# A change to a kernel

A Trainium2 kernel in raw Bass. Each change is traced through the code before it is run; then its result is given, and at the end why.

## The inputs

From the reference program:

~~~python
D_MODEL = 1024
BATCH = 1
SEQ = 512
DEPTH = 2
GRID_W = 64
NA_HEADS = 8
NA_HEAD_DIM = 64
NA_WIN_ROWS = 8
NA_WIN_COLS = 16
NA_W = NA_HEADS * NA_HEAD_DIM
RET_HEADS = 4
RET_QK_DIM = 128
RET_V_DIM = 256
RET_CHUNK = 128
RET_QK_W = RET_HEADS * RET_QK_DIM
RET_V_W = RET_HEADS * RET_V_DIM
ROPE_BASE = 10000.0
IN_SIZES = (NA_W, NA_W, NA_W, RET_QK_W, RET_QK_W, RET_V_W, RET_V_W, D_MODEL, D_MODEL)
IN_SPLITS = tuple(int(s) for s in np.cumsum(IN_SIZES)[:-1])
D_IN = int(sum(IN_SIZES))
D_FF = 2816
CONV_W = 3
PLE_DIM = 256
LN_EPS = 1e-5
GN_EPS = 1e-6
DEEPNORM_ALPHA = (2.0 * DEPTH) ** 0.25
DEEPNORM_BETA = (8.0 * DEPTH) ** -0.25
DEPTH_2 = 1
D_MIX = D_MODEL
D_POOL = D_MIX // 2
D_SSM = D_MIX - D_POOL
POOL_WINDOWS = (2, 4, 8, 16)
N_POOL_GROUPS = len(POOL_WINDOWS)
POOL_GROUP = D_POOL // N_POOL_GROUPS
SSM_GROUP = 16
N_SSM_GROUPS = D_SSM // SSM_GROUP
SSM_STATE = 64
D_FF_2 = -(-8 * D_MODEL // (3 * 256)) * 256
RMS_EPS = 1e-6
DT_MIN = 1e-3
DT_MAX = 1e-1
def setup_inputs(seed=0):
    out = dict(first_inputs(seed))
    for name, value in second_inputs(seed + 1).items():
        if name != "x":
            out[name + "_2"] = value
    return out
def setup_inputs(seed=0):
    import zlib
    import numpy as np
    out = dict(_drawn_inputs(seed))
    spreads = {}
    factors = {'na_rpb': 48.0,
     'ret_decay_b': 21.408,
     'w_branch_a': 5.518,
     'conv_b': 8.0,
     'norm_mix_2': 6.115,
     'pool_scale_2': 6.814,
     'lam_re_2': 64.0,
     'lam_im_2': 42.6,
     'log_dt_2': 43.52,
     'b_re_2': 60.344,
     'b_im_2': 60.392,
     'c_re_2': 59.288,
     'c_im_2': 59.08,
     'b_glu_2': 200.0,
     'norm_ffn_2': 16.581,
     'norm_final_2': 22.443,
     'ret_decay_f': 23.848,
     'ln1_b': 8.0,
     'ln2_b': 8.0}
    for name, (base, spread) in spreads.items():
        noise = np.random.default_rng([zlib.crc32(name.encode()), seed]).standard_normal(out[name].shape)
        drawn = base * np.exp(spread * noise) if base else spread * noise
        out[name] = __import__('jax').numpy.asarray(drawn.astype(out[name].dtype))
    for name, factor in factors.items():
        out[name] = (out[name] * factor).astype(out[name].dtype)
    return out
~~~

## The kernel

This version passes the check below. Parts that the changes do not touch are left out, as marked.

~~~python
import concourse.bass as bass
from concourse import mybir
from contextlib import ExitStack
F32 = mybir.dt.float32
F32R = mybir.dt.float32r
ALU = mybir.AluOpType
ACT = mybir.ActivationFunctionType
P = 128
T = 512
D = 1024
KT = D // P
DEPTH = 2
GRID_W, ROWS, WIN_ROWS, WIN_COLS = 64, 8, 8, 16
# ... lines 14 to 21 left out
ALPHA = (2.0 * DEPTH) ** 0.25
# ... lines 23 to 44 left out
MIX = DEPTH
# ... lines 46 to 60 left out
NORM_C, POOLS_C, SKIP_C, BGLU_C, HALF_C, QUART_C, INV_C = 0, 24, 28, 32, 36, 38, 42
MPAR = INV_C + SP_T * 16
# ... lines 63 to 73 left out
OUT_ORDER, OUT_EARLY = (0, 1, 6, 7, 2, 3, 4, 5), 6
# ... lines 75 to 80 left out
def build(nc, a, out):
    ctx = ExitStack()
    with ctx:
# ... lines 84 to 91 left out
        def sem(name):
            return ctx.enter_context(nc.semaphore(name))
# ... lines 94 to 103 left out
        pick = place("pick", [P, 4, P])
# ... lines 105 to 159 left out
        sq_out = [place(f"sq_out{i}", [P, T], offset=tmp_at + 2048 * i) for i in range(KT)]
# ... lines 161 to 167 left out
        rms_sb = place("rms_sb", [P, T], offset=z_sum_at)
# ... lines 169 to 173 left out
        mpar = place("mpar", [P, MPAR])
# ... lines 175 to 217 left out
        out_t = place("out_t", [P, KT, T], offset=xh_at)
        rstd_3 = place("rstd_3", [P, T], offset=xh_at + KT * T * 4)
# ... lines 220 to 231 left out
        U_BANK, S_BANK, T_BANK, Y_BANK, O_BANK = bank[0:2], bank[2:4], bank[4:6], bank[6], bank[7]
# ... lines 233 to 235 left out
        C_BANK, R_BANK, SHIFT_BANK = S_BANK[0], S_BANK[0], S_BANK[1]
        LN_SQ, LN_SHIFT = U_BANK[0][:, 0:P], S_BANK[1][:, 0:P]
# ... lines 238 to 270 left out
        sq_added, moments_done, shift_done = sem("early_square_added"), sem("ln_square_mean_done"), sem("late_mean_done")
        shift_sq, shift_kept, var_ready = sem("late_mean_squared"), sem("late_mean_kept"), sem("ln_variance")
        shift_spread, shifted = sem("late_mean_spread"), sem("ln_shifted")
        z_summed, sq_summed, square_mean = sem("z_summed"), sem("squares_summed"), sem("square_mean_done")
        squared = sem("squared")
        rstd_spread = sem("rstd_spread")
        lstd, lrstd, normed = sem("ln_std"), sem("ln_rstd"), sem("ln_normed")
        x_ready = sem("x_ready")
        p_in, p_hi_s, p_lo_s = sem("p_in"), sem("p_hi_done"), sem("p_lo_done")
        ple_term, zpre = sem("ple_term"), sem("z_pre_ready")
        conv_mid, conv_left = sem("conv_centre"), sem("conv_left")
        gelu_done, glu_done = sem("gelu_done"), sem("glu_done")
        g_hi_s, g_lo_s = sem("g_hi_done"), sem("g_lo_done")
        out_done = sem("out_done")
        c_in, b_in, wb_in, wp_in = sem("ssm_c_in"), sem("ssm_b_states_in"), sem("ssm_b_in"), sem("w_pool_in")
        lam_in, log_dt_in = sem("eigenvalues_in"), sem("log_dt_in")
        mpar_in = sem("mixer_small_params_in")
        prep, lam_step, powers_ready, c_ready = sem("ssm_prep_step"), sem("ssm_eigenvalue_step"), sem("ssm_phase_powers"), sem("ssm_c_powers")
        phase_c, phase_s = sem("phase_cosines"), sem("phase_sines")
        wb_step, wb_ready, wb_apart = sem("ssm_b_step"), sem("ssm_b_powers"), sem("ssm_b_apart")
# ... lines 291 to 296 stand in the diff
        state_re, state_im = sem("ssm_state_re"), sem("ssm_state_im")
        y_done, y_skip, y_gelu = sem("ssm_y_done"), sem("ssm_y_skip"), sem("ssm_y_gelu")
        yg_hi_s, yg_lo_s, y_ssm = sem("yg_hi"), sem("yg_lo"), sem("y_ssm")
        mix_hi_s, mix_lo_s = sem("mix_hi"), sem("mix_lo")
        silu_done, hidden_done = sem("silu_done"), sem("hidden_done")
        gu_hi, gu_lo = sem("hidden_hi"), sem("hidden_lo")
        rms_set = sem("rms_eps_set")
        dve_passed = sem("dve_passed")
        block = ctx.enter_context(nc.Block())
        def stand(eng, passed):
            eng.sem_inc(passed, 1)
        lam_steps = [0]
        def block_view(ap):
            return ap.rearrange("p (r b c) -> p b r c", r=ROWS, b=CB)
        def key_view(ap):
            return ap.rearrange("p (r b c) -> p b r c", r=ROWS, b=HB)
        def in_key_order(copy, dst, src, done):
            for n, (block, half) in enumerate(((0, 1), (1, 0), (1, 1), (2, 0))):
                part = src[:, :, block * P:(block + 1) * P].rearrange("p m (r h c) -> p m r h c", r=ROWS, h=2)[:, :, :, half, :]
                copy(dst[:, :, 64 * n:64 * n + 64].rearrange("p m (r c) -> p m r c", r=ROWS), part).then_inc(done, 1)
# ... lines 317 to 327 left out
        def free_before(L, r, i=0):
            return L * (LAYER_R // 2) + i + r // 2 + 1
        def after_result(L, r, i=0):
            return bank_free[r % 2], free_before(L, r, i) + 1
        @block.sync
        def _(sp):
            def load(s, u):
                src = a["w"][u] if isinstance(u, int) else a["w"][bass.ds(u, 1)].rearrange("s p n -> p (s n)")
                sp.dma_start(stage[s][:, :, :].rearrange("p t n -> p (t n)"), src).then_inc(landed[s], 16)
            def load_x(i, first, end):
                sp.dma_start(z[:, first:end, :], a["x"][:, first:end, :]).then_inc(x_in[i], 16)
# ... lines 339 to 344 left out
            sp.dma_start(delta[:, :], a["delta"]).then_inc(delta_in, 16)
            load(3, 3)
            for dst, src in ((ident, "ident"), (pick, "pick")):
                sp.dma_start(dst[:], a[src]).then_inc(pe_params_in, 16)
            sp.dma_start(masks_raw[0][:, :, :], a["masks"]).then_inc(masks_in, 16)
            sp.dma_start(rope[:, :, :], a["rope"]).then_inc(cos_sin_in, 16)
            sp.dma_start(dt[:, 0, :], a["log_dt"]).then_inc(log_dt_in, 16)
            sp.dma_start(mpar[:, :], a["mpar"]).then_inc(mpar_in, 16)
            for dst, src in ((lnp, "lnp"), (convp, "convp")):
                sp.dma_start(dst[:], a[src]).then_inc(params_in, 16)
            def load_halves(s, u, half):
                src = a["w"][u:u + 2][:, :, half * 4 * P:(half + 1) * 4 * P].rearrange("s p n -> p s n")
                sp.dma_start(stage[s][:, :, :].rearrange("p (s k) n -> p s (k n)", s=2), src).then_inc(landed[s], 16)
            mix_u = DEPTH * LAYER_U
            with sp.Fori(1, (mix_u + GLU_U0) // RING) as n:
                for s in range(RING):
                    sp.wait_ge(lo_done, n * RING + (s - RING + 1))
                    load(s, n * RING + s)
            for u in range(GLU_U0, GU_U0 + 2):
                s = u % RING
                sp.wait_ge(lo_done, mix_u + u - RING + 1)
                if u < MS_U0:
                    load(s, mix_u + STREAM_GLU + u - GLU_U0)
                elif u < MP_U0:
                    load_halves(s, mix_u + STREAM_OUT + 2 * (u - MS_U0), 1)
                elif u < GU_U0:
                    load_halves(s, mix_u + STREAM_OUT + 2 * (u - MP_U0), 0)
                else:
                    load(s, mix_u + u)
            with sp.Fori((mix_u + GU_U0 + 2) // RING, N_UNITS // RING) as n:
                for s in range(RING):
                    sp.wait_ge(lo_done, n * RING + (s - RING + 1))
                    load(s, n * RING + s)
            for first, end in ((0, 2), (2, 4), (4, 6), (6, 7), (7, 8)):
                sp.wait_ge(normed, MIX * 2 * KT + end)
                sp.dma_start(out[:, first:end, :], out_t[:, first:end, :]).then_inc(out_done, 16)
            sp.wait_ge(out_done, 16 * 5)
        @block.gpsimd
        def _(pool):
            def low_part(n, s):
                pool.wait_ge(hi_done, n * RING + (s + 1))
                pool.tensor_tensor(w_lo[s][:, :, :], stage[s][:, :, :], w_hi[s][:, :, :].bitcast(F32),
                                   ALU.subtract).then_inc(lo_done, 1)
            tt, ts = pool.tensor_tensor, pool.tensor_scalar
            lows = [0]
            def next_low():
                low_part(lows[0] // RING, lows[0] % RING)
                lows[0] += 1
            def step():
                lam_steps[0] += 1
                return lam_step, 1
            def settled():
                return lam_step, lam_steps[0]
            def two_ops(out, in0, scalar, in1, op0, op1):
                tmp = dt_tmp[:, :] if in0.shape[-1] == SP_T + ST else eig_tmp[:, 0:in0.shape[-1]]
                pool.wait_ge(*settled())
                ts(tmp, in0, scalar, None, op0).then_inc(*step())
# ... lines 402 to 556 left out
            def low_parts(first, end):
                for u in range(first, end):
# ... lines 559 to 566 left out
                    pool.wait_ge(summed, before + (k - 1))
                pool.tensor_tensor(total[:, :], tiles(0) if k == 1 else total[:, :], tiles(k), ALU.add).then_inc(summed, 1)
            def x_low(n, k):
                pool.wait_ge(x_hi, n * KT + (KT + k + 1))
                pool.wait_ge(x_ready, n * KT + (k + 1))
                tt(xl[:, k, :], z[:, k, :], xh[:, k, :].bitcast(F32), ALU.subtract).then_inc(x_lo, 1)
            z_tile = lambda k: z[:, k, :]
            for L in range(DEPTH):
                base = L * LAYER_U // RING
                if L:
                    for s in range(RING - 1):
                        low_part(base, s)
                    for k in range(KT):
                        x_low(2 * L - 1, k)
                    low_part(base, RING - 1)
                with pool.Fori(base + (1 if L else 8), base + OUT0 // RING + 1) as n:
                    for s in range(RING):
                        low_part(n, s)
                if L:
                    pool.wait_ge(moments_done, 2 * L)
# ... lines 587 to 592 stand in the diff
                down_round = DOWN0 // RING + 1
                first_round = OUT0 // RING + 3
                if L == 0:
                    lows[0] = first_round * RING
                    next_low()
                    growth_and_angle()
                    next_low()
                    exp_rest(x, turns, exp2[:, :], next_low)
                    exp_series(mag, x, p, exp2[:, :], next_low)
                    quarter_turns()
                    next_low()
                    series()
                    next_low()
                    turn()
                    next_low()
                    coefficients()
                    phase_powers(range(N_POW))
                    while lows[0] % RING:
                        next_low()
                    first_round = lows[0] // RING
# ... lines 613 to 643 left out
            def pooling(g):
# ... lines 645 to 660 left out
                tt(mean[:, 0:16], src[:, 0:16], mpar[:, INV_C + 16 * g:INV_C + 16 * g + 16], ALU.mult).then_inc(*pool_next())
# ... lines 662 to 674 left out
                pooling(g)
                mixer_low(10 + g)
            for u in range(10 + SP_T, GU_U0):
                mixer_low(u)
            sq_tile = lambda k: sq_2[k % 4][:, :]
            for k in range(1, KT - 1):
                if k % 2:
                    mixer_low(GU_U0 + k // 2)
                add_tile(rstd_2, sq_tile, k, sq_summed, 0, (squared, (MIX * 2 + 1) * KT + (k + 1)))
            for u in range(GU_U0 + 3, GU_U0 + 6):
                mixer_low(u)
            with pool.Fori(mixer_round + 6, mixer_round + (MDOWN_U0 + 10) // RING) as n:
                for s in range(RING):
                    low_part(n, s)
            sq_tile = lambda k: sq_3[k % 4][:, :]
            k = 1
            for u in range(MDOWN_U0 + 10, MIX_U):
                if k < KT - 1 and MDOWN_U0 + ((k + 1) * FT - 1) // UT + RING < u:
                    add_tile(rstd_3, sq_tile, k, sq_summed, KT - 2, (squared, (MIX * 2 + 2) * KT + (k + 1)))
                    k += 1
                low_part(mixer_round + u // RING, u % RING)
            for k in range(k, KT - 1):
                add_tile(rstd_3, sq_tile, k, sq_summed, KT - 2, (squared, (MIX * 2 + 2) * KT + (k + 1)))
        @block.tensor
        def _(pe):
            def passes(dst, lhs, rhs, start, stop, swapped=False):
                for n, (i, j) in enumerate(((0, 0), (0, 1), (1, 0))):
                    mm = pe.matmul(dst, lhs[i], rhs[j], start=start and n == 0, stop=stop and n == 2)
                return mm
            def take_unit(L, u, i=0):
                pe.wait_ge(lo_done, L * LAYER_U + i + u + 1)
            def take_bank(L, r, i=0):
                pe.wait_ge(bank_free[r % 2], free_before(L, r, i))
                return U_BANK[r % 2]
            def wt(u, k):
                s = u % RING
                return w_hi[s][:, k, :], w_lo[s][:, k, :]
            def feature_unit(L, u, r, rhs, ui=0, ri=0, inside=lambda k: None):
                take_unit(L, u, ui)
                dst = take_bank(L, r, ri)
                for k in range(KT):
                    inside(k)
                    mm = passes(dst[:, :], wt(u, k), rhs(k), k == 0, k == KT - 1)
                mm.then_inc(unit_used, 1)
            def x_parts(k):
                return xh[:, k, :], xl[:, k, :]
# ... lines 721 to 725 left out
            def first_units(L, u, r, x_done, ui=0, ri=0, parts=x_parts, inside=lambda k: None, steps=range(2, KT + 2)):
                dst = [U_BANK[(r + i) % 2][:, :] for i in range(2)]
                for k in range(KT + 4):
                    inside(k)
                    second = [c for c in range(KT) if steps[c] == k]
                    for i, low, c in ((0, False, k), (0, True, k - 1), (1, False, second[0] if second else -1), (1, True, k - 4)):
# ... lines 732 to 759 left out
            def attention(L, t):
                it = L * 4 + t
                ui, ri = t * 12, t * 6
                def take_score(n):
# ... lines 764 to 767 left out
                    return S_BANK[n % 2]
# ... lines 769 to 885 left out
            def ln_moment(dst, tile, first=False, last=False):
                for i in range(4):
                    mm = pe.matmul(dst[32 * i:32 * i + 32, :], mean_w[:, 0:32], tile[:, i * P:(i + 1) * P], start=first, stop=last)
                return mm
            def ln_spread(dst, rows, ready, done):
                pe.wait_ge(*ready)
                for i in range(4):
                    mm = pe.matmul(dst[:, i * P:(i + 1) * P], pick[:, i, :], rows, start=True, stop=True)
                mm.then_inc(done, 1)
            def spread_shift(n):
                ln_spread(SHIFT_BANK, rstd[:, P:2 * P], (shift_kept, n + 1), shift_spread)
            def spread_scale(n):
                ln_spread(R_BANK, rstd[:, 0:P], (lrstd, n + 1), rstd_spread)
            def square_sum(tile, first, last):
                for i in range(4):
                    mm = pe.matmul(S_BANK[1][32 * i:32 * i + 32, 0:P], mean_w[:, 0:32], tile[:, i * P:(i + 1) * P], start=first, stop=last)
                return mm
            def mean_square(n, total, last):
                i = n - MIX * 2 - 1
                pe.wait_ge(sq_summed, i * (KT - 2) + (KT - 2))
                square_sum(total, True, False)
                pe.wait_ge(squared, n * KT + KT)
                square_sum(last, False, True).then_inc(square_mean, 1)
            def spread(n, rs):
                pe.wait_ge(lrstd, n + 1)
                for i in range(4):
                    mm = pe.matmul(S_BANK[0][:, i * P:(i + 1) * P], pick[:, i, :], rs[:, 0:P], start=True, stop=True)
                mm.then_inc(rstd_spread, 1)
            def square_term(n, k, squares):
                pe.wait_ge(squared, n * KT + (k + 1))
                mm = square_sum(squares[k % len(squares)], k == 0, k == KT - 1)
                if k == KT - 1:
                    mm.then_inc(square_mean, 1)
            def variance(n, squares):
                for k in range(KT):
                    square_term(n, k, squares)
            def out_proj(L):
                def merged_parts(k):
                    pe.wait_ge(merged_lo, L * 8 + (k + 1))
                    return merged_p[:, k, :], merged_p[:, 8 + k, :]
                n = 2 * L
                squares = [k for k in OUT_ORDER if k < KT - 1]
                def mean_inside(k):
                    if k == 5:
                        early_mean(n, L * LN_ADDS + OUT_EARLY - 1)
# ... lines 931 to 939 stand in the diff
                def product(m):
                    for k in range(PLE_T):
                        mm = passes(PLE_BANK[m][:, :], wt(PLE0, PLE_T * m + k), (p_hi[:, k, :], p_lo[:, k, :]), k == 0, k == PLE_T - 1)
                    mm.then_inc(unit_used if m == 3 else mid_done, 1)
                for c in range(4, KT - 1):
                    pe.wait_ge(squared, n * KT + (c + 1))
                    ln_moment(LN_SQ, sq_out[squares[c]])
                pe.wait_ge(centred, n * KT + (OUT_ORDER.index(6) + 1))
                ln_moment(LN_SHIFT, z[:, 6, :], first=True)
                pe.wait_ge(*after_result(L, OUT_R0 + KT - 1))
                ln_moment(LN_SHIFT, z[:, 7, :], last=True).then_inc(shift_done, 1)
                pe.wait_ge(squared, n * KT + KT)
                ln_moment(LN_SQ, sq_out[7], last=True).then_inc(moments_done, 1)
                pe.wait_ge(p_lo_s, L + 1)
                take_unit(L, PLE0)
                product(0)
                spread_shift(n)
                spread_scale(n)
                for m in range(1, 4):
                    product(m)
# ... lines 960 to 991 left out
            def down_layer(L):
# ... lines 993 to 1003 left out
                ln_moment(LN_SQ, z_sum, first=True)
                pe.wait_ge(*after_result(L, DOWN_R0 + KT - 1))
                ln_moment(LN_SHIFT, z[:, 7, :], first=True, last=True).then_inc(shift_done, 1)
                pe.wait_ge(squared, n * KT + KT)
                ln_moment(LN_SQ, sq[0], last=True).then_inc(moments_done, 1)
# ... lines 1009 to 1016 left out
            def mixer():
                n0 = MIX * 2
# ... lines 1019 to 1084 left out
                for k in range(KT + 1):
                    if k < KT:
                        pe.wait_ge(x_hi, n0 * KT + (k + 1))
                        for u in range(3):
                            high_passes(dst[u][:, :], wt(MIN_U0 + u, k), xm_parts(k), k == 0)
                    if k:
                        pe.wait_ge(x_lo, n0 * KT + k)
# ... lines 1092 to 1095 left out
                variance(n0, sq_1)
                spread(n0, rstd_1)
# ... lines 1098 to 1115 left out
                in_unit(7, take_bank(MIX, MIN_R0 + 7))
                def pooled_products(i):
                    for g in ((), (2,), (3,), ())[i]:
                        pool_product(g)
                half_units(GLU_U0, GLU_R0, 2, *ssm_y)
                pool_product(0)
                pool_product(1)
                half_units(MS_U0, MS_R0, 4, *ssm_mix, inside=pooled_products, together=True)
                half_units(MP_U0, MP_R0, 4, *pool_mix)
                def second_norm(k):
                    if k == 6:
                        mean_square(n0 + 1, rstd_2, sq_2[(KT - 1) % 4])
                    if k == KT + 1:
                        spread(n0 + 1, rstd_2)
                first_units(MIX, GU_U0, GU_R0, (n0 + 1) * KT, inside=second_norm)
                for m in range(2, 4):
                    feature_unit(MIX, GU_U0 + m, GU_R0 + m, x_parts)
                with pe.Fori(1, FT // 2) as j:
                    for m in range(4):
                        feature_unit(MIX, GU_U0 + m, GU_R0 + m, x_parts, j * 4, j * 2)
                down(MIX, MDOWN_U0, MDOWN_R0, lambda k: (gu_lo, k + 1))
                mean_square(n0 + 2, rstd_3, sq_3[(KT - 1) % 4])
                spread(n0 + 2, rstd_3)
            pe.sem_inc(unit_used, 1)
            pe.wait_ge(consts_set, 4)
            for L in range(DEPTH):
                with pe.Fori(0, 4) as t:
                    attention(L, t)
                with pe.Fori(0, 2) as i:
                    branches(L, i)
                out_proj(L)
                ple(L)
                with pe.Fori(0, FT // 2) as j:
                    for m in range(4):
                        feature_unit(L, UP0 + m, UP_R0 + m, x_parts, j * 4, j * 2)
                down_layer(L)
            mixer()
        @block.scalar
        def _(act):
            copied = lambda dst, part: act.activation(dst, part, ACT.Copy)
            def round_ahead(L, u, i=0):
                n = u + 3
                s = n % RING
                act.wait_ge(landed[s], (L * (LAYER_U // RING) + n // RING + 1) * 16 + i * (16 // RING))
                act.wait_ge(unit_used, L * LAYER_U + i + (u + 1))
                act.activation(w_hi[s][:, :, :], stage[s][:, :, :], ACT.Copy).then_inc(hi_done, 1)
            def unit_result(L, u, i=0):
                act.wait_ge(unit_used, L * LAYER_U + i + (u + 2))
            def attention(L, t):
                it = L * 4 + t
                ui = t * 12
                def copy_out(u, dst):
                    unit_result(L, u, ui)
                    act.activation(dst, U_BANK[u % 2][:, :], ACT.Copy).then_inc(rope_in, 1)
                def copy_blocks(u, dst, scale, blocks):
                    unit_result(L, u, ui)
                    return act.activation(dst.rearrange("p (b r c) -> p b r c", b=blocks.shape[1], r=ROWS), blocks, ACT.Copy, scale=scale)
                def ret_score_hi(m):
                    act.wait_ge(s_free[m % 2], it * 6 + (4 + m // 2 + 2))
                    act.activation(pr_hi[:, m, :], pr[m % 2][:, :], ACT.Copy).then_inc(pr_hi_s, 1)
# ... lines 1176 to 1181 left out
                def probs_t(i):
# ... lines 1183 to 1185 left out
                    act.activation(pt[:, i % 2, :], T_BANK[i % 2][:, 0:KEYS], ACT.Copy).then_inc(pt_ready, 1)
# ... lines 1187 to 1206 left out
                act.activation(na_v[:, :, :].rearrange("p b n -> p (b n)"), O_BANK[:, :], ACT.Copy).then_inc(v_ready, 1)
# ... lines 1208 to 1218 left out
                for k, x in enumerate((r_q, r_k)):
                    act.wait_ge(rope_ready, it * 2 + (k + 1))
                    act.activation(r_hi[k][:, :], x[:, :], ACT.Copy).then_inc(rope_hi, 1)
# ... lines 1222 to 1225 left out
                for r in (5, 6):
                    act.activation(r_v[:, 2 * (r - 5):2 * (r - 4), :].rearrange("p n c -> p (n c)"), U_BANK[r % 2][:, :], ACT.Copy)\
# ... lines 1228 to 1232 left out
                for f in range(2):
# ... lines 1234 to 1236 left out
                    if f == 0:
                        act.wait_ge(pv_done, it * 8 + 8)
                        act.activation(ya[:, bass.ds(t, 1), :].rearrange("p s (r b c) -> p (s r) b c", r=ROWS, b=CB),
                                       Y_BANK[:, :].rearrange("p (b r c) -> p r b c", b=CB, r=ROWS), ACT.Copy)\
# ... lines 1241 to 1250 left out
            def branches(L, i):
# ... lines 1252 to 1260 left out
                for m in range(4):
                    round_ahead(L, BR0 + 4 + m, ui)
                    act.wait_ge(merged, it * 4 + (m + 1))
                    act.activation(merged_p[:, bass.ds(i * 4 + m, 1), :].rearrange("p s n -> p (s n)"),
                                   m_tmp[m % 2][:, :], ACT.Copy).then_inc(merged_hi, 1)
            def split_branch_inputs(L):
                act.wait_ge(ya_ready, L * 4 + 4)
                act.wait_ge(ot_read, L * 8 + 10)
                act.activation(ya_hi[:, :, :], ya[:, :, :], ACT.Copy).then_inc(br_hi, 1)
                for h in range(2):
                    act.activation(yb_hi[:, 4 * h:4 * h + 4, :], yb[:, 4 * h:4 * h + 4, :], ACT.Copy).then_inc(br_hi, 1)
            def sqrt_table():
                act.activation(warm[:, :], ln_eps[:, :], ACT.Sqrt)
            def square_out(L, c):
                n, k = 2 * L, OUT_ORDER[c]
                act.wait_ge(centred, n * KT + (c + 1))
                act.activation(sq_out[k][:, :], z[:, k, :], ACT.Square).then_inc(squared, 1)
            def square_down(L, c):
                n, k = 2 * L + 1, DOWN_ORDER[c]
                act.wait_ge(centred, n * KT + (c + 1))
                if k == 0:
                    act.activation(z_sum[:, :], z[:, k, :], ACT.Square).then_inc(squared, 1)
                else:
                    if k > 2:
                        act.wait_ge(sq_added, L * (DOWN_EARLY - 1) + (k - 2))
                    act.activation(SQ_BANK[k % 2][:, :], z[:, k, :], ACT.Square).then_inc(squared, 1)
            def norm(L, which):
# ... lines 1288 to 1290 left out
                act.activation((sq[0] if which else sq_out[7])[:, :], z[:, 7, :], ACT.Square).then_inc(squared, 1)
# ... lines 1292 to 1299 left out
                elif which:
                    act.wait_ge(dterm, (L * 4 + 4) * 3 + 3)
                    act.activation(d_tab[:, :], d_next[:, :], ACT.Copy).then_inc(dtab_moved, 1)
                else:
                    round_ahead(L, PLE0)
                def mixer_high(k):
                    act.wait_ge(x_ready, n * KT + (k + 1))
                    act.activation(xm_hi[:, k, :], z[:, k, :], ACT.Copy, scale=mpar[:, NORM_C + k:NORM_C + k + 1]).then_inc(x_hi, 1)
                for k in range(KT):
                    b = lnp[:, bass.ds(L, 1), 2 * which + 1, k]
                    act.wait_ge(normed, n * KT + (k + 1))
# ... lines 1311 to 1324 left out
            def up(L, j):
                it = L * FT + j * 2
                for c in range(2):
                    for half, buf in ((0, conv_a), (1, conv_b)):
# ... lines 1329 to 1332 left out
                        act.activation(buf[c][:, :], U_BANK[half][:, :], ACT.Identity,
                                       scale=convp[:, bass.ds(L, 1), 1, ch].rearrange("p l c -> p (l c)"),
# ... lines 1335 to 1338 left out
                    act.activation(g_hi[:, bass.ds(j * 2 + c, 1), :].rearrange("p s n -> p (s n)"), conv_b[c][:, :],
                                   ACT.Copy).then_inc(g_hi_s, 1)
            def root(n, dst, ready):
                act.wait_ge(*ready)
                act.wait_ge(rms_set, 1)
                act.activation(dst[:, 0:P], S_BANK[1][:, 0:P], ACT.Sqrt, bias=rms_eps[:, :]).then_inc(lstd, 1)
            def square(n, k, squares, ready):
# ... lines 1346 to 1348 left out
                act.activation(squares[k % len(squares)][:, :], z[:, k, :], ACT.Square).then_inc(squared, 1)
            def mixer():
                n0 = MIX * 2
                ahead = lambda u: round_ahead(MIX, u) if u + 3 < MIX_U else None
                after = lambda r: (bank_free[r % 2], free_before(MIX, r) + 1)
                def b_apart(j):
# ... lines 1355 to 1358 left out
                    for h in range(2):
                        act.activation(w_b2[:, j, :, :, h, :].rearrange("p c q n -> p (c q) n"),
                                       w_b[:, j, :, :, :].rearrange("p c q n -> p (c q) n"), ACT.Copy,
                                       scale=mpar[:, HALF_C + h:HALF_C + h + 1]).then_inc(wb_apart, 1)
                def pool_out(g):
                    scale = mpar[:, POOLS_C + g:POOLS_C + g + 1]
                    act.wait_ge(pool_done, g + 1)
                    bank = (Y_BANK, O_BANK, V_BANKS[:, 0, :], V_BANKS[:, 1, :])[g]
                    act.activation(mix_hi[:, g, :], bank[:, :], ACT.Copy, scale=scale).then_inc(mix_hi_s, 1)
                    act.activation(u_all[:, g, :], bank[:, :], ACT.Copy, scale=scale).then_inc(pool_scaled, 1)
                def gelu_high(q):
# ... lines 1370 to 1375 left out
                    act.activation(yg_hi[:, q, :], y, ACT.Copy).then_inc(yg_hi_s, 1)
                for k in range(KT):
                    square(n0, k, sq_1, (x_ready, (n0 - 1) * KT + (k + 1)))
                b_apart(BT - 1)
                b_apart(BT - 2)
                root(n0, rstd_1, (square_mean, 1))
# ... lines 1382 to 1386 left out
                for h in range(4):
                    act.activation(k_conv[:, :, :, h * 2 * SCH:(h + 1) * 2 * SCH].rearrange("p q k n -> p (q k) n"),
                                   T_BANK[0][:, 0:SP_T * BT * 2 * SCH].rearrange("p (a n) -> p a n", n=2 * SCH), ACT.Copy,
                                   scale=mpar[:, QUART_C + h:QUART_C + h + 1]).then_inc(kernel_ready, 1)
# ... lines 1391 to 1397 left out
                def gate(m):
# ... lines 1399 to 1404 left out
                    act.activation(glu_sig[m % 2][:, :], U_BANK[m % 2][:, :], ACT.Sigmoid,
                                   bias=mpar[:, BGLU_C + m:BGLU_C + m + 1]).then_inc(bank_free[m % 2], 1)
                def ssm_high(m):
                    act.wait_ge(y_ssm, m + 1)
                    act.activation(mix_hi[:, SP_T + m, :], u_all[:, SP_T + m, :], ACT.Copy).then_inc(mix_hi_s, 1)
# ... lines 1410 to 1427 left out
                for m in range(KT):
                    if m % 2 == 0:
                        ahead(MP_U0 + m // 2)
                    square(n0 + 1, m, sq_2, after(MP_R0 + m))
                    act.activation(xh[:, m, :], z[:, m, :], ACT.Copy,
                                   scale=mpar[:, NORM_C + KT + m:NORM_C + KT + m + 1]).then_inc(x_hi, 1)
                root(n0 + 1, rstd_2, (square_mean, 2))
                with act.Fori(0, FT // 2) as j:
                    for c in range(2):
                        u = GU_U0 + 2 * c
                        round_ahead(MIX, u, j * 4)
                        act.wait_ge(bank_free[0], free_before(MIX, GU_R0 + 2 * c, j * 2) + 1)
                        act.activation(silu[c][:, :], scaled[c][:, :], ACT.Silu).then_inc(silu_done, 1)
                        round_ahead(MIX, u + 1, j * 4)
                        act.wait_ge(hidden_done, j * 2 + (c + 1))
                        act.activation(g_hi[:, bass.ds(j * 2 + c, 1), :].rearrange("p s n -> p (s n)"), hidden[c][:, :],
                                       ACT.Copy).then_inc(gu_hi, 1)
                sqrt_table()
                sq_m = 0
                for u in range(DOWN_U):
                    ahead(MDOWN_U0 + u)
                    while sq_m < KT and ((sq_m + 1) * FT - 1) // UT < u:
                        square(n0 + 2, sq_m, sq_3, after(MDOWN_R0 + sq_m))
                        sq_m += 1
                for m in range(sq_m, KT):
                    square(n0 + 2, m, sq_3, after(MDOWN_R0 + m))
                root(n0 + 2, rstd_3, (square_mean, 3))
            act.sem_inc(bank_free[0], 1)
            act.sem_inc(bank_free[1], 1)
            act.dma_start(decay[:], a["decay"]).then_inc(decay_in, 16)
            act.dma_start(stage[1][:, :, :].rearrange("p t n -> p (t n)"), a["w"][1]).then_inc(landed[1], 16)
            act.wait_ge(consts_set, 2)
            act.activation(warm[:, :], ln_eps[:, :], ACT.Copy)
            def first_high(n):
                act.wait_ge(landed[n], 16)
                act.activation(w_hi[n][:, :, :], stage[n][:, :, :], ACT.Copy).then_inc(hi_done, 1)
            act.wait_ge(decay_in, 16)
            flat = decay[:, :, :].rearrange("p d n -> p (d n)")
            act.activation(decay_a[:, :], flat, ACT.Abs).then_inc(decay_step, 1)
            act.wait_ge(decay_step, 1)
            act.activation(decay_a[:, :], decay_a[:, :], ACT.Exp, scale=-1.0).then_inc(decay_step, 1)
            act.wait_ge(decay_step, 2)
            act.activation(decay_a[:, :], decay_a[:, :], ACT.Ln, bias=1.0).then_inc(decay_step, 1)
            first_high(0)
            for k in range(KT):
                if k < 2 or k % 2 == 0:
                    act.wait_ge(x_in[k if k < 2 else 1 + k // 2], 16)
                act.activation(xh[:, k, :], z[:, k, :], ACT.Copy).then_inc(x_hi, 1)
                if k == 1:
                    first_high(1)
            first_high(2)
            for L in range(DEPTH):
# ... lines 1480 to 1486 left out
                for k in range(KT):
                    round_ahead(L, OUT0 + k)
                    if k == 0:
                        act.wait_ge(p_in, L * 16 + 16)
                        act.activation(p_hi[:, :, :], p_raw[:, :, :], ACT.Copy).then_inc(p_hi_s, 1)
                for c in range(KT):
                    if OUT_ORDER[c] < KT - 1:
# ... lines 1494 to 1527 left out
        def _(dve):
# ... lines 1529 to 1537 left out
            def attention(L, t, last=False):
# ... lines 1539 to 1542 left out
                def mask_scores(p):
                    dve.wait_ge(bias_set, it * 4 + 4)
                    def add_bias(i):
                        cols = key_cols(i // 2)
                        dve.wait_ge(score_done, it * 12 + (i + 1))
                        dve.tensor_tensor(s_t[:, i, cols], (T_BANK if i // 2 == 1 else S_BANK)[i % 2][:, score_cols(i // 2)],
# ... lines 1549 to 1586 left out
                def na_low(i, hi, scale):
                    dve.wait_ge(na_hi, it * 2 + (i + 1))
                    blocks, n, view = (CB, P, block_view) if i == 0 else (HB, 64, key_view)
                    for b in range(blocks):
                        part = slice(b * n, (b + 1) * n)
                        op = dve.scalar_tensor_tensor(out=na_lo[i][:, part].rearrange("p (r c) -> p r c", r=ROWS),
                                                      in0=view(U_BANK[i][:, :])[:, b], scalar=scale,
# ... lines 1594 to 1620 left out
                def decay_scores(m):
                    dve.wait_ge(score_done, it * 12 + (9 + m))
                    dve.scalar_tensor_tensor(out=pr[m % 2][:, :], in0=(O_BANK if m == 2 else S_BANK[m % 2])[:, :], scalar=RET_DK ** -0.5,
# ... lines 1624 to 1694 left out
            def residual_out(L):
# ... lines 1696 to 1698 left out
                def centre(k):
# ... lines 1700 to 1703 left out
                    scale = KT / OUT_EARLY / (ALPHA if k == KT - 1 else 1.0)
                    dve.scalar_tensor_tensor(out=z[:, k, :], in0=C_BANK[:, :], scalar=-scale, in1=z[:, k, :],
# ... lines 1706 to 1708 left out
                for k in range(KT):
                    if k < KT - 1:
                        join(k + 1)
                    if k == KT - 2:
                        dve.wait_ge(mean_done, n + 1)
                        for c in OUT_ORDER[:2]:
# ... lines 1715 to 1722 left out
                    if k == KT - 2:
                        for c in OUT_ORDER[2:]:
# ... lines 1725 to 1729 left out
            def norm(L, which):
# ... lines 1731 to 1736 left out
                dve.tensor_tensor(rstd[:, 3 * P:4 * P], LN_SQ, rstd[:, 2 * P:3 * P], ALU.subtract).then_inc(var_ready, 1)
# ... lines 1738 to 1743 left out
                def scale(k):
                    if k == 0:
                        dve.wait_ge(rstd_spread, n + 1)
# ... lines 1747 to 1749 left out
                    dve.scalar_tensor_tensor(out=p_sig[k % 4][:, :], in0=z[:, k, :], scalar=lnp[:, bass.ds(L, 1), 2 * which, k],
                                             in1=R_BANK[:, :], op0=ALU.mult, op1=ALU.mult).then_inc(normed, 1)
                def mixer_low(k):
                    dve.wait_ge(x_hi, n * KT + (KT + k + 1))
                    dve.scalar_tensor_tensor(out=xm_lo[:, k, :], in0=z[:, k, :], scalar=mpar[:, NORM_C + k:NORM_C + k + 1],
# ... lines 1755 to 1758 left out
                for k in range(KT):
                    scale(k)
# ... lines 1761 to 1802 left out
            def residual_down(L):
# ... lines 1804 to 1812 left out
                def add_square(k):
                    added = L * (DOWN_EARLY - 1) + (k - 1)
                    dve.wait_ge(squared, n * KT + (k + 1))
# ... lines 1816 to 1833 left out
                    if m == KT - 1:
                        dve.wait_ge(centred, n * KT + KT)
                    dve.tensor_tensor(z[:, m, :], z[:, m, :], U_BANK[m % 2][:, :], ALU.add).then_inc(bank_free[m % 2], 1)
                    if m == KT - 2:
                        centre_early()
                    if L < DEPTH - 1 and m == 1:
                        dve.wait_ge(delta_in, L * 16 + 32)
                        decay_table(L * 4 + 4, d_next, d_next_tmp)
                    if L == DEPTH - 1 and m == 0:
                        c_first()
                    if L == DEPTH - 1 and m in (1, 2):
                        c_power(2 * m - 2)
                        c_power(2 * m - 1)
                    if L == DEPTH - 1 and m == 3:
                        phase_first()
                        for l in range(LEVELS - 2):
                            phase_level(l)
                    if L == DEPTH - 1 and m in (4, 5):
                        phase_level(LEVELS - 6 + m)
            def last_norm(n):
                dve.wait_ge(lstd, n + 1)
                dve.reciprocal(rstd_3[:, 0:P], rstd_3[:, 0:P]).then_inc(lrstd, 1)
                dve.wait_ge(rstd_spread, n + 1)
                for k in range(KT):
                    g = mpar[:, NORM_C + 2 * KT + k:NORM_C + 2 * KT + k + 1]
                    dve.scalar_tensor_tensor(out=out_t[:, k, :], in0=z[:, k, :], scalar=g, in1=S_BANK[0][:, :],
                                             op0=ALU.mult, op1=ALU.mult).then_inc(normed, 1)
            prep_steps = [0]
            def step():
                prep_steps[0] += 1
                return prep, 1
            def settled():
                return prep, prep_steps[0]
            tt, stt, ts = dve.tensor_tensor, dve.scalar_tensor_tensor, dve.tensor_scalar
            def phase_first():
                dve.wait_ge(powers_ready, N_POW)
                dve.memset(ph_c[:, :, 0:1], 1.0).then_inc(phase_c, 1)
                dve.memset(ph_s[:, :, 0:1], 0.0).then_inc(phase_s, 1)
            def phase_level(l):
                n = 1 << l
                wc, ws = (powers[:, l + N_POW - LEVELS, c, :].unsqueeze(2).to_broadcast([P, ST, n]) for c in range(2))
                c0, c1, s0, s1 = (t[:, :, half * n:(half + 1) * n] for t in (ph_c, ph_s) for half in range(2))
                dve.wait_ge(phase_c, l + 1)
                dve.wait_ge(phase_s, l + 1)
                tt(c1, c0, wc, ALU.mult).then_inc(*step())
                tt(ph_tc[:, :, 0:n], s0, ws, ALU.mult).then_inc(*step())
                tt(s1, s0, wc, ALU.mult).then_inc(*step())
# ... lines 1881 to 1952 left out
            def mixer():
                n0 = MIX * 2
                dve.wait_ge(lstd, n0 + 1)
                dve.reciprocal(rstd_1[:, :], rstd_1[:, :]).then_inc(lrstd, 1)
                dve.wait_ge(rstd_spread, n0 + 1)
                dve.tensor_copy(rms_sb[:, :], S_BANK[0][:, :]).then_inc(rms_copied, 1)
                dve.wait_ge(rms_copied, 1)
                for m in range(SP_T):
                    src = (*U_BANK, Y_BANK, O_BANK)[m]
                    unit_result(MIX, MIN_U0 + m)
                    dve.tensor_tensor(u_all[:, SP_T + m, :], src[:, :], rms_sb[:, :], ALU.mult).then_inc(bank_free[m % 2], 1)
                def pool_in(m):
                    unit_result(MIX, MIN_U0 + m)
                    dve.tensor_tensor(u_all[:, m - SP_T, :], U_BANK[m % 2][:, :], rms_sb[:, :], ALU.mult)\
# ... lines 1967 to 1972 left out
                def skip(q):
                    y = u_all[:, SP_T + q, :]
                    dve.wait_ge(y_done, q + 1)
                    dve.scalar_tensor_tensor(out=y, in0=y, scalar=mpar[:, SKIP_C + q:SKIP_C + q + 1],
# ... lines 1977 to 2028 left out
                def scaled_low(k):
                    dve.wait_ge(x_hi, (n0 + 1) * KT + (k + 1))
                    dve.scalar_tensor_tensor(out=xl[:, k, :], in0=z[:, k, :], scalar=mpar[:, NORM_C + KT + k:NORM_C + KT + k + 1],
# ... lines 2032 to 2038 left out
                dve.wait_ge(lstd, n0 + 2)
                dve.reciprocal(rstd_2[:, 0:P], rstd_2[:, 0:P]).then_inc(lrstd, 1)
                dve.wait_ge(rstd_spread, n0 + 2)
                dve.tensor_copy(rms_sb[:, :], S_BANK[0][:, :]).then_inc(rms_copied, 1)
                dve.wait_ge(rms_copied, 2)
                with dve.Fori(0, FT // 2) as j:
                    for c in range(2):
                        unit_result(MIX, GU_U0 + 2 * c, j * 4)
                        dve.tensor_tensor(scaled[c][:, :], U_BANK[0][:, :], rms_sb[:, :], ALU.mult).then_inc(bank_free[0], 1)
                        unit_result(MIX, GU_U0 + 2 * c + 1, j * 4)
                        dve.tensor_tensor(hidden[c][:, :], U_BANK[1][:, :], rms_sb[:, :], ALU.mult).then_inc(bank_free[1], 1)
# ... lines 2050 to 2065 left out
                last_norm(n0 + 2)
# ... lines 2067 to 2174 left out
def layout(inp):
# ... lines 2176 to 2193 left out
    spread = table[:, :, dr[:, None, None, :, None], dc[None, :, :, None, :] + 16]
    a["bias"] = np.ascontiguousarray(spread.reshape(DEPTH, 4, 2, P, 3 * P).transpose(0, 1, 3, 2, 4)).reshape(DEPTH * 4, P, 6 * P)
    a["ident"] = np.eye(P, dtype=f32)
    a["pick"] = np.repeat((np.arange(P)[:, None] == 32 * np.arange(4)).astype(f32)[:, :, None], P, 2)
# ... lines 2198 to 2204 left out
    for m, j in enumerate((0, 1, CB - 1)):
        q = 16 * j + cols
        first = np.clip(q - WIN_COLS // 2, 0, GRID_W - WIN_COLS)
        key = 16 * (j - 1) + 16 * np.arange(3)[:, None] + cols[None, :]
        ok = (key[None] >= first[:, None, None]) & (key[None] < first[:, None, None] + WIN_COLS)
# ... lines 2210 to 2236 left out
    a["mpar"] = np.concatenate(cols + [(part // SCH % 2 == np.arange(2)).astype(f32),
# ... lines 2238 to 2251 left out
~~~

## The check

Each version is built for the chip and then run in the instruction-level simulator with its race detector on. The run must end, and the outputs must be finite and agree with the reference within bounds. A version can fail by a data race, a semaphore race, a deadlock, NaN or inf, wrong values, a read of memory that it has not written, or a refusal by the build. The simulator fills memory that was never written with NaN and refuses most reads of bytes that still belong to an earlier tile.

## Change 1, to the kernel above

~~~diff
--- before.py
+++ after.py
@@ -291,6 +291,7 @@
         kernel_done, kernel_ready = sem("ssm_kernel_done"), sem("ssm_kernel_ready")
         pool_step, pooled, pool_done = sem("pool_step"), sem("pooled"), sem("pool_product")
         pool_scaled = sem("pool_scaled")
+        sq_paired = sem("early_squares_paired")
         rms_copied = sem("rms_scale_copied")
         v_done, v_read = sem("ssm_block_inputs"), sem("ssm_block_inputs_read")
         turned, scanned, state_part = sem("ssm_turned"), sem("ssm_scanned"), sem("ssm_state_part")
@@ -587,6 +588,11 @@
                 for k in range(KT):
                     if 1 <= k < OUT_EARLY:
                         add_tile(z_sum, z_tile, k, z_summed, L * LN_ADDS, after_result(L, OUT_R0 + k))
+                    if k == KT - 1:
+                        for c in (0, 2):
+                            pool.wait_ge(squared, 2 * L * KT + (c + 2))
+                            first, second = (sq_out[OUT_ORDER[i]][:, :] for i in (c, c + 1))
+                            tt(first, first, second, ALU.add).then_inc(sq_paired, 1)
                     low_part(base + OUT0 // RING + 1 + k // RING, k % RING)
                 for k in range(KT):
                     x_low(2 * L, k)
@@ -931,9 +937,9 @@
                 def squares_inside(k):
                     if k == 6:
                         pe.wait_ge(bank_free[0], free_before(L, PLE_R0))
-                        for c in range(4):
-                            pe.wait_ge(squared, n * KT + (c + 1))
-                            ln_moment(LN_SQ, sq_out[squares[c]], first=c == 0)
+                    if k >= 6:
+                        pe.wait_ge(sq_paired, 2 * L + (k - 5))
+                        ln_moment(LN_SQ, sq_out[squares[2 * (k - 6)]], first=k == 6)
                 for m in range(KT):
                     feature_unit(L, OUT0 + m, OUT_R0 + m, merged_parts,
                                  inside=mean_inside if m == KT - 2 else squares_inside if m == KT - 1 else lambda k: None)
~~~

### Trace

1. The diff, in order.
 - A new semaphore `sq_paired` is allocated.
 - In the GpSimd layer loop at `k == KT - 1`, two in-place adds over `sq_out` tiles (SBUF fp32, [128, 512]) are added, each after a wait on `squared`, each incrementing `sq_paired`.
 - In `squares_inside`, the four-tile loop with its four `squared` waits goes. Moments on two tiles into `LN_SQ` (U_BANK[0], columns 0 to 127) replace it, at k=6 and k=7.

2. Semaphore counts. Each layer gives two increments of `sq_paired`. For L=0 the PE waits for `2 * L + (k - 5)` = 1 at k=6 and 2 at k=7; for L=1, 3 and 4. Only GpSimd increments it, in program order, so the values agree. The `squared` targets are 16L+2 and 16L+4 with n = 2L and KT = 8, the same base as the removed waits `n * KT + (c + 1)`.

3. Can this deadlock? GpSimd reaches k=7 after the low part at index 6, which belongs to unit OUT0+10 if OUT0 is a multiple of 4. ScalarE makes its high part in `round_ahead(L, OUT0 + 7)`, waiting for `unit_used` at OUT0+8. With the initial increment that means unit OUT0+6 is finished. Unit OUT0+7, where the PE stalls, had its low part made at index 3. ScalarE runs its squares after its eight `round_ahead` calls, and the old code already needed four squares at k=6. No cycle appears.

4. Operands. `tt` is GpSimd `tensor_tensor` add with SBUF operands only. The Trainium skill's PSUM page bars GpSimd from PSUM, and `sq_out` comes from `place` with an SBUF offset (`tmp_at + 2048 * i`). Writing `first` over itself is an exact elementwise overlap.

5. PSUM group. `first=k == 6` starts `LN_SQ` at k=6, after the retained wait on `bank_free[0]`; the k=7 moment adds. Later moments for c=4, 5, 6 and for tile 7 add without start. The start still happens once per layer, as before.

6. Which tiles are paired? `OUT_ORDER` is (0, 1, 6, 7, 2, 3, 4, 5). GpSimd takes `sq_out[OUT_ORDER[i]]`. For c=0 that is tiles 0 and 1; ScalarE's first two squares are those, so `squared` at +2 covers them, and the PE reads `squares[0]` = 0. This pair is right.

7. For c=2 GpSimd takes OUT_ORDER[2] = 6 and OUT_ORDER[3] = 7. The PE list is `squares = [k for k in OUT_ORDER if k < KT - 1]` = [0, 1, 6, 2, 3, 4, 5]. Is tile 7 written at `squared` +4? ScalarE's loop has `if OUT_ORDER[c] < KT - 1`, so tile 7 is skipped; the fourth square is tile 2. Tile 7 is squared in `norm` by `act.activation((sq[0] if which else sq_out[7])[:, :], z[:, 7, :], ...)`, the eighth increment. The add therefore reads `sq_out[7]` before this layer writes it.

8. What reaches `LN_SQ`? k=6: squares of 0 and 1. k=7: `squares[2]` = 6, holding square 6 plus the old bytes of `sq_out[7]`. Then c=4, 5, 6 give tiles 3, 4, 5, and finally tile 7. Tile 2's square is never added: `range(4, KT - 1)` starts past it. The sum lacks one of eight tiles and holds foreign data, in both layers.

9. Does the late read race with ScalarE's later write of tile 7? The waits in `norm` are left out. The PE holds unit 7 on `sq_paired`, and the finished z[7] needs that unit's result, so a square that waits for the finished tile follows the GpSimd read.

10. What are the old bytes? `sq_out` overlays a temporary region at `tmp_at + 14336`; its earlier tenants are left out. If earlier temporaries wrote there, the values are finite. Bytes never written would be NaN in layer 0. A large negative content could drive the variance below zero before the root, but the mean is over 1024 features and six true squares remain.

11. Effect. `var_ready` subtracts from `LN_SQ`, so the variance is missing about an eighth plus garbage. That scales the normalised tile by several per cent per token, in both layers, feeding nonlinear and residual paths.

12. Forecast: synchronisation holds, but the second pair uses a different index list from its consumer, certain on every schedule. Finite wrong values are most likely; a refused or NaN read of the stale `sq_out[7]` is the alternative.

Verdict before the run: it gives wrong values (chance of passing: 3 in 100).

### Result

The version read memory that it had not written, or went out of bounds.

~~~text
RuntimeError: Attempt to read data for sbuf tensor sq_out7_136 (id: 93) accessed memory that's potentially conflicting with
  - yb_hi_88 (line 91, 
~~~

## Trying a fix

Step 7 found this fault: the refused `sq_out7_136` is the `second` of the pair c=2, whose bytes still belong to `yb_hi_88`. The message is cut after that name. GpSimd must index the filtered list that ScalarE and the PE follow, pairing tiles 6 and 2.

~~~diff
--- before.py
+++ after.py
@@ -592,5 +592,6 @@
                         for c in (0, 2):
                             pool.wait_ge(squared, 2 * L * KT + (c + 2))
-                            first, second = (sq_out[OUT_ORDER[i]][:, :] for i in (c, c + 1))
+                            squares = [m for m in OUT_ORDER if m < KT - 1]
+                            first, second = (sq_out[squares[i]][:, :] for i in (c, c + 1))
                             tt(first, first, second, ALU.add).then_inc(sq_paired, 1)
                     low_part(base + OUT0 // RING + 1 + k // RING, k % RING)
~~~

The pairs become (0, 1) and (6, 2), exactly the four squares counted by the waits at +2 and +4. `LN_SQ` then receives all eight: two pairs, tiles 3, 4 and 5, and tile 7. Counts and space are unchanged. The PE already needed these four squares in unit 7, so no new cycle appears. The remaining risk is an ordering in a left-out line, such as a later tenant of `sq_out`, though the PE's wait on `sq_paired` orders the adds. Chance of passing: 90 in 100.

The patched version passed the check.

The run confirms that the patched version passes in the simulator; it was not run on a chip. The patch cures the fault: both of GpSimd's pairs now name tiles squared before its waits pass, and tile 2's square reaches `LN_SQ`. No wait was added and the pairing is kept whole. The other printed places that pick tiles for the squares already filter the order: ScalarE's loop by `if OUT_ORDER[c] < KT - 1`, whose body is left out, and the PE by its own `squares` list.

## Why change 1 failed

The check's own rule decides the case: it "refuses most reads of bytes that still belong to an earlier tile". Before the change, the PE took its tiles from the filtered `squares` and waited on `squared` for each, so every tile was written before its moment.

A chip would be harmed too: the code adds leftover branch data into the sum of squares and leaves tile 2's square out, giving a wrong variance (not run).

The trace in hindsight. Steps 6 to 8 hold and decide the case. Step 10 went wrong with "If earlier temporaries wrote there, the values are finite." It assumed that stale contents flow through the add, without testing that against the check. Under the check's rule this read of `sq_out[7]` before its own write, over bytes that still belong to `yb_hi_88`, is refused; it gives no finite wrong values. Step 12 therefore ranked the outcomes backwards, although step 7 had placed the read ahead of its write and step 9 had argued that the PE's wait forces that order, for a square that waits for the finished tile.

Step 10 also miscounts: the true squares left are tiles 0, 1, 6, 3, 4, 5 and 7, which is seven, not six.

The second fault, tile 2's missing square, is real in the failing version. The patched version does not have it, since its second pair is tiles 6 and 2.

To carry over. When a change pairs tiles by indexing an order list whose other users filter it, list the tiles that each side gets and find each one's write before the read. Under this check, a tile read before its own write over reused bytes is in most cases a refused read, not a wrong value.
